# A change to a kernel

A Trainium2 kernel in raw Bass. Each change is traced through the code before it is run; then its result is given, and at the end why.

## The inputs

From the reference program:

~~~python
D_MODEL = 1024
BATCH = 1
SEQ = 1024
DEPTH = 1
CHUNK = 64
N_META = 16
Q_BLOCK = 128
NEG_INF = -1e30
RMS_EPS = 1e-6
ROPE_BASE = 10000.0
MLA_HEADS = 8
MLA_Q_LORA = 256
MLA_KV_LORA = 128
MLA_NOPE = 64
MLA_ROPE = 32
MLA_V = 64
DSA_HEADS = 8
DSA_HEAD_DIM = 64
IDX_HEADS = 8
IDX_DIM = 64
K_SEL_MAX = 256
REL_BUCKETS = 32
REL_MAX_DIST = 128
N_GROUPS = 4
EXPERTS_PER_GROUP = 8
N_EXPERTS = N_GROUPS * EXPERTS_PER_GROUP
TOP_K_EXPERTS = 2
D_EXPERT = 256
MOE_BLOCK = 128
IN_SPLITS = (
    MLA_Q_LORA,
    MLA_KV_LORA,
    MLA_ROPE,
    DSA_HEADS * DSA_HEAD_DIM,
    DSA_HEADS * DSA_HEAD_DIM,
    DSA_HEADS * DSA_HEAD_DIM,
    IDX_HEADS * IDX_DIM,
    IDX_DIM,
    IDX_HEADS,
    D_MODEL,
    D_MODEL,
)
IN_COLS = (MLA_Q_LORA + MLA_KV_LORA + MLA_ROPE + 3 * DSA_HEADS * DSA_HEAD_DIM
           + IDX_HEADS * IDX_DIM + IDX_DIM + IDX_HEADS + 2 * D_MODEL)
kernel_name = "hybrid_mla_dsa_hmoe_chunk_causal"
_drawn_inputs = setup_inputs
def setup_inputs(seed: int = 0) -> dict:
    key = jax.random.key(seed)
    ks = jax.random.split(key, 24)
    f32 = jnp.float32
    nrm = lambda k, shape, fan: jax.random.normal(k, shape, f32) * (fan ** -0.5)
    gain = lambda k, shape: 1.0 + 0.05 * jax.random.normal(k, shape, f32)
    H_A_OUT = MLA_HEADS * MLA_V
    H_B_OUT = DSA_HEADS * DSA_HEAD_DIM
    return {
        "x": jax.random.normal(ks[0], (BATCH, SEQ, D_MODEL), f32),
        "meta_tokens": jax.random.normal(ks[1], (N_META, D_MODEL), f32),
        "norm_mix_g": gain(ks[2], (DEPTH, D_MODEL)),
        "w_in": nrm(ks[3], (DEPTH, D_MODEL, IN_COLS), D_MODEL),
        "mla_cq_norm_g": gain(ks[4], (DEPTH, MLA_Q_LORA)),
        "mla_ckv_norm_g": gain(ks[5], (DEPTH, MLA_KV_LORA)),
        "w_mla_uq": nrm(ks[6], (DEPTH, MLA_Q_LORA, MLA_HEADS * (MLA_NOPE + MLA_ROPE)), MLA_Q_LORA),
        "w_mla_ukv": nrm(ks[7], (DEPTH, MLA_KV_LORA, MLA_HEADS * (MLA_NOPE + MLA_V)), MLA_KV_LORA),
        "w_branch_a": nrm(ks[8], (DEPTH, H_A_OUT, D_MODEL), H_A_OUT),
        "w_branch_b": nrm(ks[9], (DEPTH, H_B_OUT, D_MODEL), H_B_OUT),
        "w_out": nrm(ks[10], (DEPTH, D_MODEL, D_MODEL), D_MODEL),
        "rel_bias": 0.5 * jax.random.normal(ks[11], (REL_BUCKETS, DSA_HEADS), f32),
        "norm_ffn_g": gain(ks[12], (DEPTH, D_MODEL)),
        "w_router_group": nrm(ks[13], (DEPTH, D_MODEL, N_GROUPS), D_MODEL),
        "b_router_group": 0.01 * jax.random.normal(ks[14], (DEPTH, N_GROUPS), f32),
        "w_router_expert": nrm(ks[15], (DEPTH, D_MODEL, N_EXPERTS), D_MODEL),
        "b_router_expert": 0.01 * jax.random.normal(ks[16], (DEPTH, N_EXPERTS), f32),
        "w_exp_gate": nrm(ks[17], (DEPTH, N_EXPERTS, D_MODEL, D_EXPERT), D_MODEL),
        "w_exp_up": nrm(ks[18], (DEPTH, N_EXPERTS, D_MODEL, D_EXPERT), D_MODEL),
        "w_exp_down": nrm(ks[19], (DEPTH, N_EXPERTS, D_EXPERT, D_MODEL), D_EXPERT),
        "norm_final_g": gain(ks[20], (D_MODEL,)),
    }
def setup_inputs(seed=0):
    import zlib
    import numpy as np
    out = dict(_drawn_inputs(seed))
    spreads = {}
    factors = {'mla_cq_norm_g': 3.721,
     'mla_ckv_norm_g': 3.914,
     'b_router_group': 13.826,
     'b_router_expert': 13.754,
     'rel_bias': 3.605}
    for name, (base, spread) in spreads.items():
        noise = np.random.default_rng([zlib.crc32(name.encode()), seed]).standard_normal(out[name].shape)
        drawn = base * np.exp(spread * noise) if base else spread * noise
        out[name] = __import__('jax').numpy.asarray(drawn.astype(out[name].dtype))
    for name, factor in factors.items():
        out[name] = (out[name] * factor).astype(out[name].dtype)
    return out
~~~

## The kernel

This version passes the check below. Parts that the changes do not touch are left out, as marked.

~~~python
from contextlib import ExitStack
import numpy as np
import concourse.bass as bass
from concourse import mybir
ALU = mybir.AluOpType
ACT = mybir.ActivationFunctionType
AX = mybir.AxisListType
F32 = mybir.dt.float32
F32R = mybir.dt.float32r
BF16 = mybir.dt.bfloat16
I32 = mybir.dt.int32
P = 128
D = 1024
T = 1024
META = 16
L = META + T
KT = D // P
NB = T // P
EPS = 1e-6
NEG = -1e30
QL, KVL, ROPE, NOPE, VD = 256, 128, 32, 64, 64
H = 8
HD = 64
QKD = NOPE + ROPE
KSEL = 256
NG, EPG, NE, FE = 4, 8, 32, 256
BUCKETS, MAXD = 32, 128
C_LR, C_QB, C_KB, C_VB, C_QI, C_KI, C_WI, C_GA, C_GB = 0, 416, 928, 1440, 1952, 2464, 2528, 2536, 3560
LR = QL + KVL + ROPE
WID = [META + P * (i + 1) for i in range(NB)]
OFF = [sum(WID[:i]) for i in range(NB + 1)]
THIRD = [(0, 347), (347, 694), (694, L)]
REL = L + P
OVF = 15
NBLK = NE + OVF + 1
# ... lines 36 to 50 left out
    for at, table in ((K_COS, np.cos(ang)), (K_SIN, np.sin(ang))):
# ... lines 52 to 64 left out
def hybrid_layer(nc, a, out):
    ctx = ExitStack()
    with ctx:
        base = (nc.sbuf_base if isinstance(nc.sbuf_base, int) else nc.sbuf_base()) + 31 & ~31
        def at(name, shape, dt, off):
            return nc.alloc_sbuf_tensor_at(name, shape, dt, offset=base + off)
        in_use = []
        def sem(name):
            in_use.append(nc.alloc_semaphore(name=name))
            return in_use[-1]
# ... lines 75 to 90 left out
        ps = ctx.enter_context(nc.psum_tensor("ps", [P, 8, 512], F32))
        flat = ps[:, :, :].rearrange("p b n -> p (b n)")
        gates_d = dram("gates_d", (2 * KT, P, T), F32)
        rel_d = dram("rel_d", (H, P, REL), F32)
        qb_d = dram("qb_d", (4, P, T), F32)
        kb_d = dram("kb_d", (4, P, L), F32)
        vb_d = dram("vb_d", (L, H * HD), F32)
# ... lines 98 to 100 left out
        def keep(name, cols, dt=F32):
            size = (cols * (2 if dt == BF16 else 4) + 31) & ~31
            t = at(name, [P, cols], dt, small[0])
            small[0] += size
            assert small[0] <= R_H
            return t
        R_H, R_Q, R_K, R_V = 12288, 12288 + 33280, 12288 + 33280 + 32768, 12288 + 2 * 33280 + 32768
        R_M = R_V + 18432
        R_S = R_M + 9472
        R_W = R_S + 18944
        R_X = R_W + 33280
        R_END = R_X + 20480
        con = keep("con", K_W)
        identb = keep("identb", P, BF16)
        dmaskb = keep("dmaskb", 64, BF16)
# ... lines 116 to 121 left out
        ss = keep("ss", 18)
        var = keep("var", 18)
        rstd = keep("rstd", 18)
        wi = keep("wi", H * NB)
        cnt = keep("cnt", NB)
        cand = keep("cand", NB, I32)
        rej = keep("rej", NB, I32)
        bitf = keep("bitf", 1)
# ... lines 130 to 137 stand in the diff
        ident = con[:, K_ID:K_ID + P]
        hT = at("hT", [P, KT, L], F32, R_H)
        QTa = at("QTa", [P, H, T], F32, R_Q)
        KTa = at("KTa", [P, H, L], F32, R_K)
        Va = at("Va", [P, 9, H * VD], F32, R_V)
        mask = at("mask", [P, OFF[NB]], BF16, R_M)
        score = at("score", [P, OFF[NB]], F32, R_S)
        wslot = [at(f"wslot{k}", [P, KT, 512], F32, R_W + 16384 * k) for k in range(2)]
        block = nc.Block
# ... lines 147 to 152 left out
        s_con, s_gain, s_x, s_sq, s_nh, s_var, s_rstd, s_xn, s_tr, s_hT, s_cb = map(
            sem, ["s_con", "s_gain", "s_x", "s_sq", "s_nh", "s_var", "s_rstd", "s_xn", "s_tr", "s_hT", "s_cb"])
        s_wqi, s_wki, s_rel, s_relp, s_relc, s_reld = map(
            sem, ["s_wqi", "s_wki", "s_rel", "s_relp", "s_relc", "s_reld"])
        s_xs = [s_x] + [sem(f"s_x{k}") for k in range(1, 4)]
# ... lines 158 to 160 left out
        with block() as blk:
            @blk.sync
            def _(sp):
                for b in range(9):
                    if b >= 4:
                        sp.wait_ge(s_xn, b - 3)
                    src = a["x"][0, P * b:P * (b + 1), :] if b < NB else a["meta_tokens"]
# ... lines 168 to 271 left out
            def _(sp):
                sp.wait_ge(s_ij, 8)
                sp.dma_start(g_raw[0][:, :, :], w_in[:, :, piece_col[0]:piece_col[0] + 256]).then_inc(s_gws[0], 16)
                sp.wait_ge(s_ij, 11)
                sp.dma_start(g_raw[1][:, :, :], w_in[:, :, piece_col[1]:piece_col[1] + 256]).then_inc(s_gws[1], 16)
                sp.wait_ge(s_reld, 16)
# ... lines 278 to 414 left out
        with block() as blk:
# ... lines 416 to 496 left out
            def _(pool):
                for k in range(4, KT):
                    rest_rows(pool, k, s_hp)
                pool.wait_ge(s_wl, 1)
                for p in range(1, NP):
                    rest(pool, p)
            @blk.vector
            def _(dve):
# ... lines 505 to 547 left out
                for i in range(NB):
                    dve.memset(mask[0:64, OFF[i + 1] - 64:OFF[i + 1]], NEG).then_inc(s_fl, 1)
# ... lines 550 to 554 left out
        rtmp = at("rtmp", [P, 4, H, 16], F32, R_W + 26624)
        qtok = [at(f"qtok{k}", [P, H, QKD], F32, R_X + 12352 + 3072 * k) for k in range(2)]
        s_lr, s_lsq, s_lv, s_lrs, s_ln, s_lc, s_lt, s_le, s_ka = map(
            sem, ["s_lr", "s_lsq", "s_lv", "s_lrs", "s_ln", "s_lc", "s_lt", "s_le", "s_ka"])
        s_qp, s_qn, s_qt, s_qea, s_qed, s_kv, s_kva, s_kvd = map(
            sem, ["s_qp", "s_qn", "s_qt", "s_qea", "s_qed", "s_kv", "s_kva", "s_kvd"])
        kv_jobs = [("k", h, n) for h in range(H) for n in range(3)] + [("v", t, 0) for t in range(9)]
# ... lines 562 to 567 stand in the diff
                def transposes(b):
                    r = rows[b]
                    pe.wait_ge(s_ln, b + 1)
                    if b >= 2:
                        pe.wait_ge(s_le, b - 1)
                        pe.wait_ge(s_ka, b - 1)
# ... lines 574 to 576 left out
                    pe.transpose(ps[0:96, 2 + b % 2, 384:384 + r], krx[b % 2][0:r, :],
                                 ident[0:r, 0:r]).then_inc(s_lt, 1)
# ... lines 579 to 643 left out
            def kv_copy(eng, n, done):
                kind, i, part = kv_jobs[n]
                eng.wait_ge(s_kv, n + 1)
                bank = ps[:, 4 + n % 4, :]
                copy = eng.copy if n % 2 == 0 else eng.tensor_copy
                if kind == "k":
                    lo, hi = THIRD[part]
                    copy(KTa[0:NOPE, i, lo:hi], bank[0:NOPE, 0:hi - lo]).then_inc(done, 1)
                else:
                    r = min(P, L - P * i)
                    copy(Va[0:r, i, :], bank[0:r, :]).then_inc(done, 1)
            @blk.scalar
            def _(act):
                for b in range(9):
                    r = rows[b]
                    act.wait_ge(s_lr, b + 1)
                    bank = ps[0:r, b % 2, :]
                    if b:
                        act.wait_ge(s_lsq, 2 * b)
                    if b < NB:
                        act.activation(lrj[0:r, 0:QL], bank[:, 0:QL], ACT.Square,
                                       accum_out=ss[0:r, 2 * b:2 * b + 1]).then_inc(s_lsq, 1)
                    else:
                        act.copy(ss[0:r, 2 * b:2 * b + 1], con[0:r, 0:1]).then_inc(s_lsq, 1)
                    act.activation(lrj[0:r, QL:QL + KVL], bank[:, QL:QL + KVL], ACT.Square,
                                   accum_out=ss[0:r, 2 * b + 1:2 * b + 2]).then_inc(s_lsq, 1)
                    if b >= 1:
                        rope_rows(act, b - 1)
                rope_rows(act, 8)
                for b in range(NB):
                    act.wait_ge(s_qt, b + 1)
                    src = ps[0:QKD, 2 * (b % 2), :].rearrange("p (h n) -> p h n", h=4)
# ... lines 676 to 681 stand in the diff
                    r = rows[b]
                    pool.wait_ge(s_lsq, 2 * (b + 1))
                    for k, n in enumerate((QL, KVL)):
                        pool.tensor_scalar(var[0:r, 2 * b + k:2 * b + k + 1], ss[0:r, 2 * b + k:2 * b + k + 1],
                                           1.0 / n, EPS, ALU.mult, ALU.add).then_inc(s_lv, 1)
# ... lines 687 to 690 left out
            def _(dve):
                chain = [0]
                def link(ins):
                    chain[0] += 1
                    ins.then_inc(s_lc, 1)
# ... lines 696 to 700 left out
                def latents_out(b):
                    r = rows[b]
                    dve.wait_ge(s_lt, b + 1)
                    bank = ps[:, 2 + b % 2, :]
# ... lines 705 to 718 left out
                for b in range(9):
# ... lines 720 to 730 left out
                    kr = bank[:, QL + KVL:LR]
# ... lines 732 to 750 left out
                           qtok[b % 2][:, :, 80:96], c, s, t)
                    linked()
                    dve.sem_inc(s_qn, 1)
                    if b >= 1:
                        q_out(dve, b - 1)
# ... lines 756 to 971 stand in the diff
                pool.wait_ge(s_wb, 32)
        recycle()
        wo = [at(f"wo{k}", [P, KT, 512], F32, (R_V, R_W + 16384)[k]) for k in range(2)]
        wo_rest = [at(f"wo_rest{k}", [P, KT, 512], F32R, (R_V, R_W + 16384)[k]) for k in range(2)]
        wo_lead = [at(f"wo_lead{k}", [P, KT, (512, 256, 256)[k]], F32R, (R_K, R_M, R_S)[k]) for k in range(3)]
        wo_part = [(0, 0, 512), (1, 0, 256), (1, 256, 512)]
        s_ow, s_ol = sem("s_ow"), sem("s_ol")
        def wo_leading(act, n):
            half, lo, hi = wo_part[n]
            act.copy(wo_lead[n][:, :, :], wo[half][:, :, lo:hi]).then_inc(s_ow, 1)
        def wo_remainder(dve, n):
            half, lo, hi = wo_part[n]
            dve.wait_ge(s_ow, n + 1)
            dve.tensor_tensor(wo_rest[half][:, :, lo:hi], wo[half][:, :, lo:hi],
                              wo_lead[n][:, :, :].bitcast(F32), ALU.subtract).then_inc(s_ol, 1)
# ... lines 987 to 989 left out
        s_wo, s_gt, s_bp, s_y1, s_y2, s_y3 = map(
            sem, ["s_wo", "s_gt", "s_bp", "s_y1", "s_y2", "s_y3"])
        s_gts = [s_gt, sem("s_gt1")]
# ... lines 993 to 1019 left out
            def _(act):
                act.wait_ge(s_wo, 32)
                for n in range(2):
                    wo_leading(act, n)
# ... lines 1024 to 1039 left out
            def _(pool):
                for n in range(16):
                    m, part = n // 2, n % 2
                    pool.wait_ge(s_y1, n + 1)
                    pool.wait_ge(s_y2, n + 1)
                    pool.tensor_tensor(yT[:, m, 512 * part:512 * (part + 1)], ytmp[n % 2][:, 0, :],
                                       ytmp[n % 2][:, 1, :], ALU.add).then_inc(s_y3, 1)
# ... lines 1047 to 1126 left out
                def turn(b):
                    act.wait_ge(s_t2, 2 * b + 1)
                    if b >= 2:
                        act.wait_ge(s_rp, b - 1)
                    act.copy(x2T[b % 2][:, 0:4, :], ps[:, 4, :].rearrange("p (k n) -> p k n", k=4)).then_inc(s_t2a, 1)
# ... lines 1132 to 1160 left out
                def turn(b):
                    dve.wait_ge(s_t2, 2 * b + 2)
                    if b >= 2:
                        dve.wait_ge(s_rp, b - 1)
                    dve.tensor_copy(x2T[b % 2][:, 4:8, :],
                                    ps[:, 5, :].rearrange("p (k n) -> p k n", k=4)).then_inc(s_t2d, 1)
# ... lines 1167 to 1248 left out
    top = t("r_top", 2, NB)
    wgt = t("r_wgt", 2, NB)
    OH = t("r_OH", 2, NB, NE)
    both = t("r_both", NB, NE, dt=BF16)
# ... lines 1253 to 1261 left out
    e_of, p_of, b_of, q_of, s_of, blk_of = (t(f"r_{n}_of", N2) for n in "epbqsk")
# ... lines 1263 to 1266 left out
    tokf, hi, emp, tok2 = (t(f"r_tok{k}", NBLK) for k in range(4))
# ... lines 1268 to 1271 left out
    keep = R_H
# ... lines 1273 to 1281 left out
        def _(sp):
            for u in range(U):
                load_expert(sp, wts, u, u)
        @blk.scalar
        def _(act):
            act.wait_ge(s_rx, 1)
            act.activation(e4[:, :, :], e4[:, :, :], ACT.Exp).then_inc(s_rx, 1)
            act.wait_ge(s_rx, 3)
            act.activation(ev[:, :, :], ev[:, :, :], ACT.Exp).then_inc(s_rx, 1)
# ... lines 1291 to 1462 left out
    ident = con[:, K_ID:K_ID + P]
# ... lines 1464 to 1470 left out
        def _(sp):
            with sp.Fori(1, NE // U) as r:
                for u in range(U):
                    sp.wait_ge(S["m_y"], r * U + (u + 1 - U))
                    load_expert(sp, wts, r * U + u, u)
# ... lines 1476 to 1553 left out
            def turn(n, r, u, first, up=True, ahead=True):
                if up:
                    gate_up(pe, n + 1, r + (u + 1) // U, (u + 1) % U, first)
                hidden_T(pe, n, u, first)
                if ahead:
                    xpose(pe, n + 2, r + (u + 2) // U, (u + 2) % U, False)
                down(pe, n, u, first)
# ... lines 1561 to 1672 left out
        def _(sp):
            with any_used(sp), sp.Fori(0, OVF) as b:
                with used(sp, b):
                    e = sp.value_load(ov_e[0:1, bass.ds(b, 1)], min_val=0, max_val=NE - 1)
                    sp.wait_ge(S["o_done"], b + 1)
                    load_expert(sp, wts, e, 0)
# ... lines 1679 to 1726 left out
        def _(act):
            with any_used(act), act.Fori(0, OVF) as b:
                with used(act, b):
                    act.wait_ge(S["o_gu"], b + 1)
                    act.activation(sg[:, :], ps[:, 2, 0:FE], ACT.Sigmoid).then_inc(S["o_sg"], 1)
# ... lines 1732 to 1782 left out
        def _(pool):
            for b in range(NB):
                pool.wait_ge(s_sq, b + 1)
                pool.tensor_scalar(var[:, b:b + 1], ss[:, b:b + 1], 1.0 / D, EPS, ALU.mult, ALU.add).then_inc(s_v, 1)
                pool.wait_ge(s_v, b + 1)
                pool.tensor_tensor(rstd[:, b:b + 1], var[:, b:b + 1], nhalf[:, b:b + 1], ALU.pow).then_inc(s_r, 1)
# ... lines 1789 to 1821 left out
~~~

## The check

Each version is built for the chip and then run in the instruction-level simulator with its race detector on. The run must end, and the outputs must be finite and agree with the reference within bounds. A version can fail by a data race, a semaphore race, a deadlock, NaN or inf, wrong values, a read of memory that it has not written, or a refusal by the build. The simulator fills memory that was never written with NaN and refuses most reads of bytes that still belong to an earlier tile.

## Change 1, to the kernel above

~~~diff
--- before.py
+++ after.py
@@ -130,8 +130,10 @@
         biti = keep("biti", 1, I32)
         need = keep("need", NB)
         negm = keep("negm", 4)
-        den = keep("den", 4)
-        rec = keep("rec", 4)
+        den = keep("den", 16)
+        rec = keep("rec", 16)
+        top = keep("top", 2)
+        otok = [keep(f"otok{k}", 4 * P) for k in range(2)]
         rbias = keep("rbias", 36)
         rl = keep("rl", NB * 36)
         iota = con[:, K_IOTA:K_IOTA + P]
@@ -562,6 +564,11 @@
         cosv = con[:, K_COS:K_COS + 144].rearrange("p (b f) -> p b f", b=9)
         sinv = con[:, K_SIN:K_SIN + 144].rearrange("p (b f) -> p b f", b=9)
         scale_a = float((NOPE + ROPE) ** -0.5)
+        q_lead = [at(f"q_lead{k}", [P, T], F32R, R_H + 4096 * k) for k in range(2)]
+        q_rest0 = at("q_rest0s", [P, T], F32R, R_H + 8192)
+        KH0 = at("KH0s", [P, L], F32R, R_H + 16640)
+        KL0 = at("KL0s", [P, L], F32R, R_H + 16640 + 8320)
+        s_h0 = sem("s_h0")
         with block() as blk:
             @blk.tensor
             def _(pe):
@@ -676,6 +683,14 @@
                     act.mul(QTa[0:QKD, 0:4, P * b:P * (b + 1)], src, scale_a).then_inc(s_qea, 1)
                 for n in range(0, len(kv_jobs), 2):
                     kv_copy(act, n, s_kva)
+                    if n == 4:
+                        act.wait_ge(s_qea, NB)
+                        act.copy(q_lead[0][0:QKD, :], QTa[0:QKD, 0, :]).then_inc(s_h0, 1)
+                    if n == 8:
+                        act.wait_ge(s_ka, 9)
+                        act.wait_ge(s_kva, 2)
+                        act.wait_ge(s_kvd, 1)
+                        act.copy(KH0[0:QKD, :], KTa[0:QKD, 0, :]).then_inc(s_h0, 1)
             @blk.gpsimd
             def _(pool):
                 for b in range(9):
@@ -756,216 +771,364 @@
                 q_out(dve, NB - 1)
                 for n in range(1, len(kv_jobs), 2):
                     kv_copy(dve, n, s_kvd)
-        pexp = [at(f"pexp{k}", [P, 1152], F32, R_X + 4608 * k) for k in range(2)]
-        pT = [at(f"pT{k}", [P, 9, P], F32, R_X + 9216 + 4608 * k) for k in range(2)]
-        otok = [at(f"otok{k}", [P, P], F32, R_X + 18432 + 512 * k) for k in range(4)]
-        sbias = [at(f"sbias{k}", [P, L], F32, R_W + 16384 + 4160 * k) for k in range(2)]
-        NST = 2 * NB * (H // 2)
-        st = [(j, i, u) for j in range(H // 2) for q in range(NB // 2) for u in range(2) for i in (q, NB - 1 - q)]
-        sbank = [0, 2]
-        def finished(n):
-            return n // 4 * 2 + n % 4 - 2 if 0 <= n < NST and n % 4 >= 2 else None
-        turns, of_step = [], []
-        for n in range(NST + 2):
-            of_step.append(len(turns))
-            if finished(n - 2) is not None:
-                turns.append(("o", n - 2, 0))
-            if n < NST:
-                turns += [("p", n, g) for g in range((st[n][1] + 5) // 4)]
-        of_step.append(len(turns))
-        last_p = {n: k for k, (kind, n, _) in enumerate(turns) if kind == "p"}
-        def attention(tag, q_of, k_of, v, o_out, sparse, tbias, loads):
-            (s_qk, s_mx, s_ml, s_ex, s_t, s_ea, s_ed, s_pv, s_rc, s_on, s_z) = map(
-                sem, [tag + x for x in ("qk", "mx", "ml", "ex", "t", "ea", "ed", "pv", "rc", "on", "z")])
-            def copied(eng, k):
-                eng.wait_ge(s_ea, k // 2 + 1)
-                if k:
-                    eng.wait_ge(s_ed, (k + 1) // 2)
-            with block() as blk:
-                @blk.sync
-                def _(sp):
-                    for dst, src, done, pairs in loads:
-                        if pairs:
-                            sp.wait_ge(s_qk, 2 * NB * pairs)
-                        sp.dma_start(dst, src).then_inc(done, 16)
-                @blk.tensor
-                def _(pe):
-                    def qk(n):
-                        j, i, u = st[n]
-                        if n >= 2:
-                            pe.wait_ge(s_mx if sparse else s_ex, n - 1)
-                        o, w = sbank[n % 2] * 512, WID[i]
-                        for c in range(0, w, 512):
-                            m = min(512, w - c)
-                            dst = flat[:, o + c:o + c + m]
-                            if sparse:
-                                pe.matmul(dst, identb[:, :], mask[:, OFF[i] + c:OFF[i] + c + m],
-                                          start=True, stop=False)
-                                mm = pe.matmul(dst, q_of(j, i, u), k_of(j, u, c, m), start=False, stop=True)
-                            else:
-                                lo = max(c, w - 64)
-                                tail = lo < c + m
-                                mm = pe.matmul(dst, q_of(j, i, u), k_of(j, u, c, m), start=True,
-                                               stop=not tail)
-                                if tail:
-                                    mm = pe.matmul(flat[:, o + lo:o + c + m], identb[:, :],
-                                                   dmaskb[:, lo - (w - 64):c + m - (w - 64)],
-                                                   start=False, stop=True)
-                        mm.then_inc(s_qk, 1)
-                    def turn(k):
-                        kind, n, g = turns[k]
-                        if kind == "p":
-                            pe.wait_ge(s_ex, n + 1)
-                        else:
-                            pe.wait_ge(s_on, n + 1)
-                        if k >= 2:
-                            pe.wait_ge(s_ea if k % 2 == 0 else s_ed, k // 2)
-                        bank = ps[:, 5 + k % 2, :]
-                        if kind == "p":
-                            for t in range(4 * g, min(4 * g + 4, st[n][1] + 2)):
-                                mm = pe.transpose(bank[:, P * (t % 4):P * (t % 4 + 1)],
-                                                  pexp[n % 2][:, P * t:P * (t + 1)], ident)
-                        else:
-                            mm = pe.transpose(bank[:, 0:P], otok[finished(n) % 4][:, :], ident)
-                        mm.then_inc(s_t, 1)
-                    def pv(n):
-                        j, i, u = st[n]
-                        if sparse and n == 0:
-                            pe.wait_ge(s_vb, 32)
-                        copied(pe, last_p[n])
-                        if n >= 1:
-                            pe.wait_ge(s_on, n)
-                        h = 2 * j + u
-                        for t in range(i + 2):
-                            r = P if t <= i else META
-                            mm = pe.matmul(ps[:, 7, 0:VD], pT[n % 2][0:r, t, :],
-                                           v[0:r, t, VD * h:VD * (h + 1)], start=(t == 0), stop=(t == i + 1))
-                        mm.then_inc(s_pv, 1)
-                    pe.wait_ge(s_z, 2)
-                    if sparse:
-                        pe.wait_ge(s_qb, 16)
-                        pe.wait_ge(s_kb, 16)
-                    qk(0)
-                    for n in range(NST + 2):
-                        if n + 1 < NST:
-                            qk(n + 1)
-                        mine = range(of_step[n], of_step[n + 1])
-                        for k in mine[:2]:
-                            turn(k)
-                        if 1 <= n <= NST:
-                            pv(n - 1)
-                        for k in mine[2:]:
-                            turn(k)
-                def copies(eng, n, parity, late=False):
-                    mine = range(of_step[n], of_step[n + 1])
-                    for k in mine[2:] if late else mine[:2]:
-                        if k % 2 != parity:
-                            continue
-                        kind, m, g = turns[k]
-                        eng.wait_ge(s_t, k + 1)
-                        copy = eng.copy if parity == 0 else eng.tensor_copy
-                        bank = ps[:, 5 + k % 2, :]
-                        if kind == "p":
-                            if m >= 2:
-                                eng.wait_ge(s_pv, m - 1)
-                            c = min(4, st[m][1] + 2 - 4 * g)
-                            ins = copy(pT[m % 2][:, 4 * g:4 * g + c, :],
-                                       bank[:, 0:P * c].rearrange("p (t q) -> p t q", t=c))
-                        else:
-                            j, i, _u = st[m]
-                            ins = copy(o_out[:, j, P * i:P * (i + 1)], bank[:, 0:P])
-                        ins.then_inc(s_ea if parity == 0 else s_ed, 1)
-                @blk.scalar
-                def _(act):
-                    def exp(n):
-                        i = st[n][1]
-                        act.wait_ge(s_ml, n + 1)
-                        if n >= 2:
-                            act.wait_ge(s_t, last_p[n - 2] + 1)
-                        if n >= 4:
-                            act.wait_ge(s_rc, n - 3)
-                        o, w = sbank[n % 2] * 512, WID[i]
-                        src = sbias[n % 2][:, 0:w] if sparse else flat[:, o:o + w]
-                        act.activation(pexp[n % 2][:, 0:w], src, ACT.Exp, bias=negm[:, n % 4:n % 4 + 1],
-                                       scale=1.0, accum_out=den[:, n % 4:n % 4 + 1]).then_inc(s_ex, 1)
-                    act.wait_ge(s_z, 2)
-                    exp(0)
-                    for n in range(NST + 2):
-                        copies(act, n, 0)
-                        if n + 1 < NST:
-                            exp(n + 1)
-                        copies(act, n, 0, late=True)
-                @blk.vector
-                def _(dve):
-                    def row_max(n):
-                        j, i, u = st[n]
-                        dve.wait_ge(s_qk, n + 1)
-                        o, w = sbank[n % 2] * 512, WID[i]
-                        if n >= 4:
-                            dve.wait_ge(s_ex, n - 3)
-                        if sparse:
-                            h = 2 * j + u
-                            if n >= 2:
-                                dve.wait_ge(s_ex, n - 1)
-                                dve.wait_ge(s_ml, n - 1)
-                            dve.wait_ge(s_tb[h], 16)
-                            c = P * (NB - 1 - i)
-                            dve.tensor_tensor_reduce(sbias[n % 2][:, 0:w], flat[:, o:o + w],
-                                                     tbias[:, h, c:c + w], 1.0, -3.0e38, ALU.add,
-                                                     ALU.max, rec[:, n % 2:n % 2 + 1]).then_inc(s_mx, 1)
-                            dve.wait_ge(s_mx, n + 1)
-                            dve.tensor_scalar(negm[:, n % 4:n % 4 + 1], rec[:, n % 2:n % 2 + 1], -1.0, None,
-                                              ALU.mult).then_inc(s_ml, 1)
-                        else:
-                            dve.tensor_reduce(negm[:, n % 4:n % 4 + 1], flat[:, o:o + w], AX.X, ALU.max,
-                                              negate=True).then_inc(s_ml, 1)
-                    def norm(n):
-                        dve.wait_ge(s_ex, n + 1)
-                        if n >= 2:
-                            dve.wait_ge(s_on, n - 1)
-                        dve.reciprocal(rec[:, 2 + n % 2:3 + n % 2], den[:, n % 4:n % 4 + 1]).then_inc(s_rc, 1)
-                        dve.wait_ge(s_rc, n + 1)
-                        dve.wait_ge(s_pv, n + 1)
-                        slot = n // 4 * 2 % 4 + n % 2
-                        before = n - n % 4 - 8 + n % 2 + 2
-                        if before >= 0:
-                            dve.wait_ge(s_t, turns.index(("o", before, 0)) + 1)
-                        u = st[n][2]
-                        dve.tensor_scalar(otok[slot][:, VD * u:VD * (u + 1)], ps[:, 7, 0:VD],
-                                          rec[:, 2 + n % 2:3 + n % 2], None, ALU.mult).then_inc(s_on, 1)
-                    for k in range(2):
-                        dve.memset(pexp[k][:, :], 0.0).then_inc(s_z, 1)
-                    row_max(0)
-                    for n in range(NST + 2):
-                        if n + 1 < NST:
-                            row_max(n + 1)
-                        copies(dve, n, 1)
-                        copies(dve, n, 1, late=True)
-                        if 1 <= n <= NST:
-                            norm(n - 1)
+                    if n == 7:
+                        dve.wait_ge(s_h0, 1)
+                        dve.tensor_tensor(q_rest0[0:QKD, :], QTa[0:QKD, 0, :], q_lead[0][0:QKD, :].bitcast(F32),
+                                          ALU.subtract).then_inc(s_h0, 1)
+                    if n == 13:
+                        dve.wait_ge(s_h0, 3)
+                        dve.tensor_tensor(KL0[0:QKD, :], KTa[0:QKD, 0, :], KH0[0:QKD, :].bitcast(F32),
+                                          ALU.subtract).then_inc(s_h0, 1)
+        KH = [at(f"KH{k}", [P, L], F32R, R_H + 16640 + 4160 * k) for k in range(2)]
+        KL = [at(f"KL{k}", [P, L], F32R, R_H + 16640 + 8320 + 4160 * k) for k in range(2)]
+        VS = [at(f"VS{k}", [P, 9, 2 * VD], F32R, R_W + 16384 + 7168 + 4608 * k) for k in range(2)]
+        px_lo = [at(f"px{i}", [P, P * (i + 2)], F32, R_W + 16384 + 512 * ((0, 2, 5, 9)[i])) for i in range(4)]
+        px_hi = [[at(f"px{nm}{i}", [P, P * (i + 2)], F32, home + 512 * (0, 6, 13, 21)[i - 4]) for i in range(4, NB)]
+                 for nm, home in (("a", R_S), ("b", R_H))]
+        RING = 4
+        pH = [at(f"pH{k}", [P, 512], F32R, R_X + 4096 * k) for k in range(RING)]
+        pL = [at(f"pL{k}", [P, 512], F32R, R_X + 4096 * k + 2048) for k in range(RING)]
+        oT = [at(f"oT{k}", [P, 512], F32, R_X + 4096 * RING + 2048 * k) for k in range(2)]
+        otmp = [at(f"otmp{k}", [P, 4, VD], F32, R_S + 16384 + 1024 * k) for k in range(2)]
         OaT = at("OaT", [P, 4, T], F32, R_W)
         ObT = at("ObT", [P, 4, T], F32, R_S)
-        QbT = at("QbT", [P, 4, T], F32, R_Q)
-        KbT = at("KbT", [P, 4, L], F32, R_K)
-        Vb = at("Vb", [P, 9, H * HD], F32, R_V)
-        tbias = at("tbias", [P, H, L], F32, R_H)
-        s_qb, s_kb, s_vb = sem("s_qb"), sem("s_kb"), sem("s_vb")
-        s_tb = [sem(f"s_tb{h}") for h in range(H)]
+        q_rest = [at(f"q_rest{k}", [P, T], F32R, R_H + 8192 + 4096 * k) for k in range(2)]
+        KR = [at(f"KR{k}", [P, L], F32, R_K + 4160 * k) for k in range(2)]
+        QR = [at(f"QR{k}", [P, T], F32, R_K + 8320 + 4096 * k) for k in range(2)]
+        QS = [at(f"QS{k}", [P, T], F32R, R_Q + 4096 * k) for k in range(2)]
+        sbias = [at(f"sbias{k}", [P, L], F32, R_V + 4160 * k) for k in range(2)]
+        tb = [at(f"tb{k}", [P, L], F32, (R_Q + 8192, R_V + 8320)[k]) for k in range(2)]
+        VR = [at(f"VR{k}", [P, 9, HD], F32, (R_Q + 12352, R_V + 12480)[k]) for k in range(2)]
+        wbr = [at(f"wbr{k}", [P, 4, D], F32, (R_Q + 16384, R_K + 16640)[k]) for k in range(2)]
+        s_qr, s_kr, s_vd, s_tb = ([sem(f"s_{nm}{k}") for k in range(2)] for nm in ("qr", "kr", "vd", "tb"))
+        s_wb = sem("s_wb")
         skewed = [bass.AP(tensor=rel_d.tensor, offset=h * P * REL + P - 1, ap=[[REL - 1, P], [1, L]])
                   for h in range(H)]
-        attention("a_", lambda j, i, u: QTa[0:QKD, 2 * j + u, P * i:P * (i + 1)],
-                  lambda j, u, c, m: KTa[0:QKD, 2 * j + u, c:c + m], Va, OaT, False, None,
-                  [(tbias[:, h, :], skewed[h], s_tb[h], 0) for h in range(H)]
-                  + [(QbT[:, :, :], qb_d.rearrange("j p t -> p j t"), s_qb, 2),
-                     (KbT[:, :, :], kb_d.rearrange("j p t -> p j t"), s_kb, 2)])
-        wbr = [at(f"wbr{k}", [P, 4, D], F32, (R_Q + 16384, R_K + 16640)[k]) for k in range(2)]
-        s_wb = sem("s_wb")
-        attention("b_", lambda j, i, u: QbT[64 * u:64 * u + 64, j, P * i:P * (i + 1)],
-                  lambda j, u, c, m: KbT[64 * u:64 * u + 64, j, c:c + m], Vb, ObT, True, tbias,
-                  [(Vb[:, 0:8, :], vb_d[0:T, :].rearrange("(t p) c -> p t c", p=P), s_vb, 0),
-                   (Vb[0:META, 8, :], vb_d[T:L, :], s_vb, 0)]
-                  + [(wbr[k][:, :, :], a[name][0].rearrange("(k p) c -> p k c", p=P), s_wb, 0)
-                   for k, name in enumerate(("w_branch_a", "w_branch_b"))])
+        HH = 2 * H
+        NSS = 2 * HH
+        ORDER = ((0, 1, 2, 3), (4, 5, 7, 6))
+        NTILE = (5, 9)
+        SB = (0, 3 * 512)
+        def sparse(s):
+            return s >= 2 * H
+        def block_of(g):
+            return ORDER[g // 4 % 2][g % 4]
+        def chunks(w):
+            edge = 0 if w <= 512 else w // 2 if w <= 1024 else (w - 512) // 2
+            cuts = [0] + list(range(edge, w, 512)) * (edge > 0) + [w]
+            return (512 - edge) % 512, list(zip(cuts, cuts[1:]))
+        def scores(g):
+            return SB[g % 2] + chunks(WID[block_of(g)])[0]
+        def low(s, t):
+            return P * max(0, t - 1 - 4 * (s % 2))
+        def px(s, i):
+            return px_lo[i] if i < 4 else px_hi[int(sparse(s))][i - 4]
+        turns, qk_after = [], {}
+        for s in range(NSS + 2):
+            mine = [("p", s, t) for t in range(NTILE[s % 2])] if s < NSS else []
+            if s >= 2 and (s - 2) // 2 % 2 == 1:
+                mine.insert(2, ("o", s - 2, 0))
+            if 1 <= s <= NSS:
+                mine.insert(4, ("q", s - 1, 0))
+            if s < NSS:
+                ahead = {0: 4 * s + 5, 1: 4 * s + 6, 3: 4 * s + 7} if s % 2 == 0 else \
+                        {0: 4 * s + 4, 1: 4 * s + 5, 3: 4 * s + 6, 5: 4 * s + 7, 8: 4 * s + 8}
+                for b, g in ahead.items():
+                    if g < 4 * NSS:
+                        qk_after[len(turns) + b] = g
+            turns += mine
+        turn_of = {turn: k for k, turn in enumerate(turns)}
+        p_no = {turn: k for k, turn in enumerate(t for t in turns if t[0] == "p")}
+        final_p = max(k for k, turn in enumerate(turns) if turn[0] == "p")
+        pv_after = {k: [n for n in range(k + 1) if turns[n][0] == "p" and min(n + 2, final_p) == k]
+                    for k in range(len(turns))}
+        o_no = {turn: k for k, turn in enumerate(t for t in turns if t[0] == "o")}
+        FIRST = 5
+        def last_tile(s):
+            return ("p", s, NTILE[s % 2] - 1)
+        def bank_of(k):
+            return ps[:, 5 + k % 2, :]
+        (s_qk, s_mx, s_ml, s_ex, s_t, s_ld, s_rs, s_pv, s_ot, s_qa, s_rc, s_om, s_oe, s_z, s_vz, s_hl, s_hr, s_vl,
+         s_vr) = map(sem, ["s_qk", "s_mx", "s_ml", "s_ex", "s_t", "s_ld", "s_rs", "s_pv", "s_ot", "s_qa", "s_rc",
+                           "s_om", "s_oe", "s_z", "s_vz", "s_hl", "s_hr", "s_vl", "s_vr"])
+        with block() as blk:
+            @blk.sync
+            def _(sp):
+                for h in range(H):
+                    j, u, k, hh = h // 2, h % 2, h % 2, H + h
+                    sp.wait_ge(s_hr, 6 if h < 2 else 2 * (hh - 2) - 1)
+                    for dup in range(2):
+                        sp.dma_start(QR[k][64 * dup:64 * (dup + 1), :], qb_d[j, 64 * u:64 * (u + 1), :]
+                                     ).then_inc(s_qr[k], 16)
+                    if h >= 2:
+                        sp.wait_ge(s_hr, 2 * (hh - 2))
+                    for dup in range(2):
+                        sp.dma_start(KR[k][64 * dup:64 * (dup + 1), :], kb_d[j, 64 * u:64 * (u + 1), :]
+                                     ).then_inc(s_kr[k], 16)
+                    if h == 1:
+                        sp.wait_ge(s_vr, 2 * H)
+                    if h >= 2:
+                        sp.wait_ge(s_mx, 8 * (h - 1))
+                    sp.dma_start(tb[k][:, :], skewed[h]).then_inc(s_tb[k], 16)
+                    if h >= 2:
+                        sp.wait_ge(s_vr, 2 * (hh - 1))
+                    c = slice(HD * h, HD * (h + 1))
+                    sp.dma_start(VR[k][:, 0:8, :], vb_d[0:T, c].rearrange("(t p) c -> p t c", p=P)
+                                 ).then_inc(s_vd[k], 16)
+                    sp.dma_start(VR[k][0:META, 8, :], vb_d[T:L, c]).then_inc(s_vd[k], 16)
+                    if h == 1:
+                        sp.wait_ge(s_hr, 2 * (H - 1))
+                        for k, name in enumerate(("w_branch_a", "w_branch_b")):
+                            sp.dma_start(wbr[k][:, :, :], a[name][0].rearrange("(k p) c -> p k c", p=P)
+                                         ).then_inc(s_wb, 16)
+            @blk.tensor
+            def _(pe):
+                def qk(g):
+                    s, i = g // 4, block_of(g)
+                    hh = s // 2
+                    if g % 8 == 0:
+                        if hh == 0:
+                            pe.wait_ge(s_h0, 4)
+                        else:
+                            pe.wait_ge(s_hr, 2 * hh)
+                    if g >= 2:
+                        if sparse((g - 2) // 4):
+                            pe.wait_ge(s_mx, g - 8 * H - 1)
+                        else:
+                            pe.wait_ge(s_ex, g - 1)
+                    o, w, own = scores(g), WID[i], slice(P * i, P * (i + 1))
+                    _, parts = chunks(w)
+                    kh, kl = KH[hh % 2], KL[hh % 2]
+                    if sparse(s):
+                        q = QS[hh % 2][:, own]
+                        for lo, hi in parts:
+                            pe.matmul(flat[:, o + lo:o + hi], identb[:, :], mask[:, OFF[i] + lo:OFF[i] + hi],
+                                      start=True, stop=False)
+                        for lo, hi in parts:
+                            pe.matmul(flat[:, o + lo:o + hi], q, kh[:, lo:hi], start=False, stop=False)
+                        for lo, hi in parts:
+                            mm = pe.matmul(flat[:, o + lo:o + hi], q, kl[:, lo:hi], start=False, stop=True)
+                    else:
+                        qh, ql = q_lead[hh % 2][0:QKD, own], q_rest[hh % 2][0:QKD, own]
+                        for lo, hi in parts:
+                            pe.matmul(flat[:, o + lo:o + hi], qh, kh[0:QKD, lo:hi], start=True, stop=False)
+                        for lo, hi in parts:
+                            pe.matmul(flat[:, o + lo:o + hi], qh, kl[0:QKD, lo:hi], start=False, stop=False)
+                        for lo, hi in parts:
+                            pe.matmul(flat[:, o + lo:o + hi], ql, kh[0:QKD, lo:hi], start=False, stop=hi < w)
+                        mm = pe.matmul(flat[:, o + w - 64:o + w], identb[:, :], dmaskb[:, :], start=False, stop=True)
+                    mm.then_inc(s_qk, 1)
+                def turn(k):
+                    kind, s, t = turns[k]
+                    if kind == "p" and t == 0:
+                        pe.wait_ge(s_ex, 4 * s + 4)
+                        pe.wait_ge(s_z, 8 if s < 2 * H + 1 else 12)
+                    if kind == "q":
+                        pe.wait_ge(s_ot, s + 1)
+                    if kind == "o":
+                        pe.wait_ge(s_om, s + 1)
+                    if k >= 2:
+                        before = turns[k - 2]
+                        if before[0] == "p":
+                            pe.wait_ge(s_rs, p_no[before] + 1)
+                        elif before[0] == "q":
+                            pe.wait_ge(s_qa, before[1] + 1)
+                        else:
+                            pe.wait_ge(s_oe, o_no[before] + 1)
+                    bank = bank_of(k)
+                    for b in range(low(s, t) // P if kind == "p" else 0, 4):
+                        dst = bank[:, P * b:P * (b + 1)]
+                        if kind == "p":
+                            mm = pe.transpose(dst, px(s, 4 * (s % 2) + b)[:, P * t:P * (t + 1)], ident)
+                        elif kind == "q":
+                            mm = pe.transpose(dst, oT[s % 2][:, P * b:P * (b + 1)], ident)
+                        else:
+                            mm = pe.transpose(dst, otok[s % 2][:, P * b:P * (b + 1)], ident)
+                    mm.then_inc(s_t, 1)
+                def pv(k):
+                    kind, s, t = turns[k]
+                    hh, n, lo = s // 2, p_no[turns[k]], low(s, t)
+                    if t == 0:
+                        pe.wait_ge(s_vr, 2 * (hh + 1))
+                        if s >= 1:
+                            pe.wait_ge(s_ot, s)
+                    pe.wait_ge(s_rs, n + 1)
+                    v, dst = VS[hh % 2][:, t, :], ps[:, 7, lo:512]
+                    pe.matmul(dst, v, pH[n % RING][:, lo:512], start=(t == 0), stop=False)
+                    pe.matmul(dst, v, pL[n % RING][:, lo:512], start=False,
+                              stop=(t == NTILE[s % 2] - 1)).then_inc(s_pv, 1)
+                for g in range(FIRST):
+                    qk(g)
+                for k in range(len(turns)):
+                    turn(k)
+                    for n in pv_after[k]:
+                        pv(n)
+                    if k in qk_after:
+                        qk(qk_after[k])
+            @blk.scalar
+            def _(act):
+                def exp(g):
+                    s, i = g // 4, block_of(g)
+                    act.wait_ge(s_ml, g + 1)
+                    if s >= 2:
+                        act.wait_ge(s_t, turn_of[("p", s - 2, i + 1)] + 1)
+                    if s >= 4:
+                        act.wait_ge(s_rc, s - 3)
+                    o, w, c = scores(g), WID[i], 4 * (s % 4) + i % 4
+                    src = sbias[g % 2][:, 0:w] if sparse(s) else flat[:, o:o + w]
+                    act.activation(px(s, i)[:, 0:w], src, ACT.Exp, bias=negm[:, g % 4:g % 4 + 1], scale=1.0,
+                                   accum_out=den[:, c:c + 1]).then_inc(s_ex, 1)
+                for g in range(FIRST):
+                    exp(g)
+                for k in range(len(turns)):
+                    kind, s, t = turns[k]
+                    if kind == "p":
+                        n, lo = p_no[turns[k]], low(s, t)
+                        act.wait_ge(s_t, k + 1)
+                        if n >= RING:
+                            act.wait_ge(s_pv, n - RING + 1)
+                        act.copy(pH[n % RING][:, lo:512], bank_of(k)[:, lo:512]).then_inc(s_ld, 1)
+                    elif kind == "o":
+                        act.wait_ge(s_t, k + 1)
+                        to, j = (ObT, s // 4 - 4) if sparse(s) else (OaT, s // 4)
+                        act.copy(to[:, j, 512 * (s % 2):512 * (s % 2 + 1)], bank_of(k)).then_inc(s_oe, 1)
+                    for before in pv_after[k]:
+                        done = turns[before][1]
+                        if turns[before] != last_tile(done):
+                            continue
+                        act.wait_ge(s_pv, p_no[turns[before]] + 1)
+                        if done >= 2:
+                            act.wait_ge(s_t, turn_of[("q", done - 2, 0)] + 1)
+                        act.copy(oT[done % 2][:, :], ps[:, 7, :]).then_inc(s_ot, 1)
+                    if k - 1 in qk_after:
+                        exp(qk_after[k - 1])
+            @blk.vector
+            def _(dve):
+                def pads(s, blocks):
+                    for i in blocks:
+                        dve.memset(px(s, i)[:, WID[i]:P * (i + 2)], 0.0).then_inc(s_z, 1)
+                def row_max(g):
+                    s, i = g // 4, block_of(g)
+                    if g == 4 * (2 * H + 1):
+                        dve.wait_ge(s_qk, 8 * H)
+                        pads(s, range(4, NB))
+                    dve.wait_ge(s_qk, g + 1)
+                    o, w = scores(g), WID[i]
+                    if g >= 4:
+                        dve.wait_ge(s_ex, g - 3)
+                    if sparse(s):
+                        h = s // 2 - H
+                        dve.wait_ge(s_ex, g - 1)
+                        dve.wait_ge(s_ml, g - 1)
+                        if g % 8 == 0:
+                            dve.wait_ge(s_tb[h % 2], 16 * (h // 2 + 1))
+                            dve.wait_ge(s_vr, 2 * H)
+                        c = P * (NB - 1 - i)
+                        dve.tensor_tensor_reduce(sbias[g % 2][:, 0:w], flat[:, o:o + w], tb[h % 2][:, c:c + w],
+                                                 1.0, -3.0e38, ALU.add, ALU.max,
+                                                 top[:, g % 2:g % 2 + 1]).then_inc(s_mx, 1)
+                        dve.wait_ge(s_mx, g - 8 * H + 1)
+                        dve.tensor_scalar(negm[:, g % 4:g % 4 + 1], top[:, g % 2:g % 2 + 1], -1.0, None,
+                                          ALU.mult).then_inc(s_ml, 1)
+                    else:
+                        dve.tensor_reduce(negm[:, g % 4:g % 4 + 1], flat[:, o:o + w], AX.X, ALU.max,
+                                          negate=True).then_inc(s_ml, 1)
+                pads(0, range(NB))
+                for g in range(FIRST):
+                    row_max(g)
+                for k in range(len(turns)):
+                    kind, s, t = turns[k]
+                    if kind == "p":
+                        if t == 0:
+                            dve.wait_ge(s_ex, 4 * s + 4)
+                            c = 4 * (s % 4)
+                            if s >= 4:
+                                dve.wait_ge(s_om, s - 3)
+                            dve.reciprocal(rec[:, c:c + 4], den[:, c:c + 4]).then_inc(s_rc, 1)
+                        n, lo = p_no[turns[k]], low(s, t)
+                        dve.wait_ge(s_ld, n + 1)
+                        dve.tensor_tensor(pL[n % RING][:, lo:512], bank_of(k)[:, lo:512],
+                                          pH[n % RING][:, lo:512].bitcast(F32), ALU.subtract).then_inc(s_rs, 1)
+                    elif kind == "q":
+                        dve.wait_ge(s_t, k + 1)
+                        if s >= 2:
+                            dve.wait_ge(s_om, s - 1)
+                        both = bank_of(k).rearrange("p (b l c) -> p b c l", b=4, l=2)
+                        dve.tensor_reduce(otmp[s % 2][:, :, :], both, AX.X, ALU.add).then_inc(s_qa, 1)
+                    if k in qk_after:
+                        row_max(qk_after[k])
+            @blk.gpsimd
+            def _(pool):
+                def scaled(s):
+                    u, c = s // 2 % 2, 4 * (s % 4)
+                    pool.wait_ge(s_qa, s + 1)
+                    pool.wait_ge(s_rc, s + 1)
+                    if s >= 4:
+                        before = ("o", 4 * (s // 4) - 4 + 2 + s % 2, 0)
+                        pool.wait_ge(s_t, turn_of[before] + 1)
+                    pool.tensor_tensor(otok[s % 2][:, :].rearrange("p (b c) -> p b c", b=4)[:, :, VD * u:VD * (u + 1)],
+                                       otmp[s % 2][:, :, :],
+                                       rec[:, c:c + 4].unsqueeze(2).to_broadcast([P, 4, VD]),
+                                       ALU.mult).then_inc(s_om, 1)
+                def values(hh):
+                    if hh >= 2:
+                        pool.wait_ge(s_pv, p_no[last_tile(2 * (hh - 2) + 1)] + 1)
+                    if hh < H:
+                        raw = Va[:, :, VD * hh:VD * (hh + 1)]
+                    else:
+                        pool.wait_ge(s_vd[hh % 2], 32 * ((hh - H) // 2 + 1))
+                        raw = VR[hh % 2][:, :, :]
+                    to = VS[hh % 2]
+                    pool.tensor_copy(to[:, 0:8, 0:VD], raw[:, 0:8, :]).then_inc(s_vl, 1)
+                    pool.tensor_copy(to[0:META, 8, 0:VD], raw[0:META, 8, :]).then_inc(s_vl, 1)
+                    pool.wait_ge(s_vl, 2 * (hh + 1))
+                    pool.tensor_tensor(to[:, 0:8, VD:2 * VD], raw[:, 0:8, :], to[:, 0:8, 0:VD].bitcast(F32),
+                                       ALU.subtract).then_inc(s_vr, 1)
+                    pool.tensor_tensor(to[0:META, 8, VD:2 * VD], raw[0:META, 8, :], to[0:META, 8, 0:VD].bitcast(F32),
+                                       ALU.subtract).then_inc(s_vr, 1)
+                def queries(hh):
+                    k = hh % 2
+                    if hh < H:
+                        pool.tensor_copy(q_lead[k][0:QKD, :], QTa[0:QKD, hh, :]).then_inc(s_hl, 1)
+                        pool.wait_ge(s_hl, 2 * hh - 1)
+                        pool.tensor_tensor(q_rest[k][0:QKD, :], QTa[0:QKD, hh, :], q_lead[k][0:QKD, :].bitcast(F32),
+                                           ALU.subtract).then_inc(s_hr, 1)
+                    else:
+                        pool.wait_ge(s_qr[k], 32 * ((hh - H) // 2 + 1))
+                        pool.tensor_copy(QS[k][:, :], QR[k][:, :]).then_inc(s_hl, 1)
+                        pool.wait_ge(s_hl, 2 * hh - 1)
+                        pool.tensor_tensor(QS[k][64:128, :], QR[k][64:128, :], QS[k][64:128, :].bitcast(F32),
+                                           ALU.subtract).then_inc(s_hr, 1)
+                        pool.wait_ge(s_hr, 2 * hh - 1)
+                def keys(hh):
+                    k = hh % 2
+                    if hh < H:
+                        rows_k, raw = QKD, KTa[0:QKD, hh, :]
+                    else:
+                        pool.wait_ge(s_kr[k], 32 * ((hh - H) // 2 + 1))
+                        rows_k, raw = P, KR[k][:, :]
+                    pool.tensor_copy(KH[k][0:rows_k, :], raw).then_inc(s_hl, 1)
+                    pool.wait_ge(s_hl, 2 * hh)
+                    pool.tensor_tensor(KL[k][0:rows_k, :], raw, KH[k][0:rows_k, :].bitcast(F32),
+                                       ALU.subtract).then_inc(s_hr, 1)
+                for k in range(2):
+                    pool.memset(VS[k][:, 8, :].bitcast(F32), 0.0).then_inc(s_vz, 1)
+                pool.wait_ge(s_vz, 2)
+                values(0)
+                queries(1)
+                for s in range(NSS):
+                    hh = (s + 1) // 2
+                    if s % 2 == 1:
+                        if hh < HH:
+                            values(hh)
+                        if hh + 1 < HH:
+                            pool.wait_ge(s_qk, 8 * hh)
+                            queries(hh + 1)
+                    elif hh + 1 < HH:
+                        keys(hh + 1)
+                    if s >= 1:
+                        scaled(s - 1)
+                scaled(NSS - 1)
         with block() as blk:
             @blk.gpsimd
             def _(pool):
~~~

### Trace

1. Hunks in order.
 - `keep`: `den`, `rec` grow to 16 columns; `top` (2) and `otok` (2 x 512 columns) are new in the small region.
 - New aliases in R_H (`q_lead`, `q_rest0`, `KH0`, `KL0`) and `s_h0`.
 - ACT splits head 0 of Q and K after kv jobs 4 and 8.
 - DVE makes the residuals after jobs 7 and 13.
 - `attention(...)`, called twice, becomes one block of 32 half-heads: scores in banks 0-4, turns in 5/6, PV in 7; SP streams heads into `QR`, `KR`, `tb`, `VR`; Pool splits operands.

2. Small region. Growth is 32+32 bytes for `den`/`rec`, 32 for `top`, 4096 for `otok`: 4192. The limit is `assert small[0] <= R_H` (12288). `K_W` and several `keep` lines are left out, so no total can be formed and the verdict does not rest on it.

3. Layout in bytes.
 - `px_lo` ends at R_W+16384+(9+5)*512 = +23552, exactly where `VS` starts; `VS` ends at +32768, under 33280.
 - `px_hi` ends at 21*512+4608 = 15360, below `otmp` (R_S+16384) and below `KH` (R_H+16640).
 - `pH`/`pL`/`oT`: 16384+4096 = 20480, all of R_X.
 - `wbr[1]` ends at R_K+33024; `VR[1]` at R_V+14784. All fit.

4. `s_h0`. Does a wait accept the wrong increment? ACT adds 1 for `q_lead[0]`, later 1 for `KH0`; DVE adds 1 for `q_rest0`, and 1 for `KL0` after waiting 3. The wait for 1 can only be met once `q_lead[0]` is done, because the `KH0` copy follows it on ACT, whose queue the Trainium skill's PSUM page calls strict FIFO. Three requires all of the first three; PE's 4 requires all four. `KH0` reads K head 0: jobs 0 and 2 (`s_kva` 2), job 1 (`s_kvd` 1), rope rows (`s_ka` 9). Q head 0 has `s_qea` NB. These overwrite `hT`; ACT passed `s_lr` 9 before, and DVE follows ACT's increments. Whether an unprinted line keeps anything else in R_H then is not visible.

5. Pool counts. `queries(1)` gives `s_hl` 1, `s_hr` 1; `keys(1)` gives 2, 2; in general `queries(hh)` is 2hh-1 and `keys(hh)` 2hh, matching `wait_ge(s_hl, 2 * hh - 1)` and `2 * hh`. PE's `wait_ge(s_hr, 2 * hh)` at g=8 needs 2, at g=64 needs 16, at g=120 needs 30. Overwriting `q_lead[0]` by `queries(2)` waits `s_qk` 8, all of head 0's scores. `keys(2)` comes later on Pool, so the same wait covers `KH[0]`.

6. Score banks. `SB = (0, 1536)`, so odd g starts in bank 3. Could a three-bank block reach bank 5, where the turns write? `chunks(1040)`: edge 264, start 248, cuts 0, 264, 776, 1040: three banks. `ORDER` puts block 7 at position 2, an even g: banks 0-2. Odd widths are 272, 528 (no, 528 is block 4).

7. Correcting that list: odd positions hold blocks 1, 3, 5, 6, of widths 272, 528, 784, 912, each at most two banks: 3 and 4. Cut 528 is 264+264 from start 248, so chunks end on bank edges. Bank 5 is never touched by scores.

8. Score reuse. `qk(g)` waits exp(g-2) through `s_ex` g-1 in the dense half; for sparse g-2, `s_mx` g-65, exactly the count after row_max(g-2). `negm`, `top` and `sbias` reuse wait `s_ex` g-3, `s_ml` g-1 and `s_ex` g-1.

9. Deadlock in the schedule. Section s=1 runs qk 8, 9, 10, 11, 12 after indices 0, 1, 3, 5, 8. qk(9) needs exp(7), placed on ACT at index 4 of section 0. qk(10) at index 3 needs exp(8), on ACT at index 1. exp(12) belongs to s=3 and waits the turn ("p",1,5), index 6 since "q" sits at 4; ACT reaches exp(12) at index 9. In later sections, with "o" at 2, that tile is index 7, still before. Section 2's first turn needs `s_ex` 12, exp(11), ACT index 6 of section 1. No cycle.

10. Turns and PV. `turn(k)` waits the consumer of k-2: `s_rs`, `s_qa` or `s_oe`. `s_rs` follows DVE, which follows ACT by `s_ld`, so both readers of a bank are done and never overlap. `pv` lags two turns; the ring slot wait `s_pv` n-3 concerns a turn at least four back. Bank 7: PV of s starts at index 2 after `s_ot` s; ACT's `oT` copy for s-1 comes at index 1. Is the tail drained? `pv_after` gathers the remaining tiles at `final_p`; then o30, q31, o31, with `scaled(30)` in the loop and `scaled(31)` after it.

11. Partial columns. Tile t reads blocks with i >= t-1; `low(1,8)` = 384, only block 7. Each `px` has 16 valid columns in its final tile and a zeroed pad; `s_z` 8, later 12, is waited. `VS[:, 8, :]` is zeroed before `values`, so its rows 16-127 are not NaN. The t=0 start covers all 512 columns.

12. R_H second set of `px`. DVE at g=68 waits `s_qk` 64 before `pads`, so dense `q_lead`/`q_rest` reads are over; exp(68) waits that row_max by `s_ml`.

13. SP overwrites. `QR` covers K heads 2, 3; `KR` heads 0, 1; `tb[0]`/`VR[0]` Q heads 2, 3. `s_hr` 6 means `keys(3)` and `queries(3)` are done. `tb[1]`/`VR[1]` lie in `Va` and wait `s_vr` 16; DVE waits the same before `sbias`. `wbr` waits `s_hr` 14, through `keys(7)`. For h=2: `s_hr` 15 and 16, `s_mx` 8, `s_vr` 18, all producible before `values(10)` needs them. Each paired load is waited at its full 32.

14. `otok`, `ObT`, values. `scaled(4)` waits the turn ("o",2); `otmp` reuse waits `s_om`. `ObT` starts being written at s=18's "o", long after the dense `px_hi` transposes on PE, through `s_t`. Numerics: QS rows are [qh; ql] against doubled KH and KL, giving all four products; dense omits only ql·kl. V halves are summed by the (l) reduction. Pool touches no PSUM operand; DVE's subtract has one PSUM input.

15. Weighing: nothing followed to a failure. The riskiest access is head 0's early split inside R_H, closed on the printed lines by `act.wait_ge(s_lr, b + 1)` at b=8 and by `pe.wait_ge(s_h0, 4)`. Remaining doubt is the unseen small-region total and builder details. The forecast is a pass.

Verdict before the run: it passes the check (chance of passing: 79 in 100).

### Result

The version read memory that it had not written, or went out of bounds.

~~~text
RuntimeError: Attempt to read data for sbuf tensor KH0_4497 (id: 91) accessed memory that's potentially conflicting with
  - KH0s_3677 (line 70, 
~~~

## Trying a fix

The message is cut. It names a read of tensor `KH0_4497`, declared as `KH[0]` with name "KH0", and an owner `KH0s_3677`, the separate tensor behind variable `KH0`. Both lie at R_H + 16640. ACT writes head 0 through `KH0` in the earlier block. The first dense matmul of `qk(0)` reads `kh`, which is `KH[0]`, through a handle that never wrote these bytes. `s_h0` 4 orders the work but does not make two tensors one. The added list `KH` set it off. `KL0`/`KL[0]` (R_H + 24960) and `q_rest0`/`q_rest[0]` (R_H + 8192) repeat the slip; `q_lead` does not, as one list serves both blocks. The repair must give writer and reader one handle, so each list takes the early tensor as entry 0, which keeps the early split.

~~~diff
--- before.py
+++ after.py
@@ -780,6 +780,6 @@
                         dve.tensor_tensor(KL0[0:QKD, :], KTa[0:QKD, 0, :], KH0[0:QKD, :].bitcast(F32),
                                           ALU.subtract).then_inc(s_h0, 1)
-        KH = [at(f"KH{k}", [P, L], F32R, R_H + 16640 + 4160 * k) for k in range(2)]
-        KL = [at(f"KL{k}", [P, L], F32R, R_H + 16640 + 8320 + 4160 * k) for k in range(2)]
+        KH = [KH0, at("KH1", [P, L], F32R, R_H + 16640 + 4160)]
+        KL = [KL0, at("KL1", [P, L], F32R, R_H + 16640 + 8320 + 4160)]
         VS = [at(f"VS{k}", [P, 9, 2 * VD], F32R, R_W + 16384 + 7168 + 4608 * k) for k in range(2)]
         px_lo = [at(f"px{i}", [P, P * (i + 2)], F32, R_W + 16384 + 512 * ((0, 2, 5, 9)[i])) for i in range(4)]
@@ -793,5 +793,5 @@
         OaT = at("OaT", [P, 4, T], F32, R_W)
         ObT = at("ObT", [P, 4, T], F32, R_S)
-        q_rest = [at(f"q_rest{k}", [P, T], F32R, R_H + 8192 + 4096 * k) for k in range(2)]
+        q_rest = [q_rest0, at("q_rest1", [P, T], F32R, R_H + 8192 + 4096)]
         KR = [at(f"KR{k}", [P, L], F32, R_K + 4160 * k) for k in range(2)]
         QR = [at(f"QR{k}", [P, T], F32, R_K + 8320 + 4096 * k) for k in range(2)]
~~~

Head 0's three split operands are now read through the tensors that wrote them, at unchanged addresses, shapes and dtypes. Later even heads write and read the same handles. No semaphore count or space total changes. The failure came at the first score matmul, so most of the new block is still untried: a fault in its later overlays or in the left-out use of R_H may have been hidden. The recounted waits make a pass likely. Chance of passing: 84 in 100.

The patched version passed the check.

The run confirms that reading head 0's operands through the tensors that wrote them satisfies the check; the patched version was not run on a chip. Addresses, shapes, dtypes, instructions and waits stay as they were, so the patch only quiets the check and gives up no overlap. Allocating the three lists before the split, and letting the split write through their entry 0, would give the same handles. The `KL` and `q_rest` hunks were not tested alone.

## Why change 1 failed

The deciding rule is the stated check, which refuses a read of bytes that still belong to an earlier tile. Before the change, `attention` read `QTa` and `KTa` through the same tensors that the earlier block wrote, so no second handle stood between. Only the checker objects: address, shape and dtype agree, and `pe.wait_ge(s_h0, 4)` follows all four writes.

The trace in hindsight. Step 4 fell short. It asked whether "a wait accept[s] the wrong increment", counted `s_h0` correctly and checked the order of the split's inputs, but never compared the handle that the split writes with the handle that PE reads. Step 3 placed `KH` at R_H+16640, and step 1 listed `KH0` in R_H, yet the two were not put side by side. Step 15 then closed the riskiest access with `pe.wait_ge(s_h0, 4)`, which orders the read but does not change whose tile it is.

The printed code showed it: `at("KH0s", ...)` against `at(f"KH{k}", ...)`, and in `qk` the line `kh, kl = KH[hh % 2], KL[hh % 2]`. For hh = 0 no Pool `keys` call supplies a write, since `keys(hh + 1)` starts at 1. Step 6 also slips in its aside "528 is block 4": `WID[3]` is 528 and block 4 is 656 wide, which step 7 puts right by listing block 3 at 528. The semaphore counts in step 5 hold, and so do the score banks in step 7.

To carry over. When a change prepares a buffer early through one allocation and a later block reads the same address through another, check for each read that the bytes were written through that same tensor. Under this check, equal offsets and a correct semaphore do not suffice.
